# A change to a kernel

A Trainium2 kernel in raw Bass. Each change is traced through the code before it is run; then its result is given, and at the end why.

## The inputs

From the reference program:

~~~python
D_MODEL = 1024
BATCH = 1
SEQ = 512
DEPTH = 1
N_META = 16
HEAD_DIM = 64
SB_HEADS = D_MODEL // (2 * HEAD_DIM)
RW_HEADS = D_MODEL // (2 * HEAD_DIM)
SB_WIDTH = SB_HEADS * HEAD_DIM
RW_WIDTH = RW_HEADS * HEAD_DIM
DECAY_LORA = 64
AAA_LORA = 64
GATE_LORA = 128
RW_SHIFT_WIDTH = 3 * RW_WIDTH + DECAY_LORA + AAA_LORA + GATE_LORA
P_IN = 3 * SB_WIDTH + RW_SHIFT_WIDTH + 2 * D_MODEL
D_FF = -(-8 * D_MODEL // (3 * 256)) * 256
Q_BLOCK = 128
RMS_EPS = 1e-6
GN_EPS = 64e-5
kernel_name = 'hybrid_stickbreak_rwkv7_block'
_drawn_inputs = setup_inputs
def setup_inputs(seed: int = 0) -> dict:
    key = jax.random.key(seed)
    ks = jax.random.split(key, 26)
    nrm = lambda k, shape, s: jax.random.normal(k, shape, jnp.float32) * s
    L = DEPTH
    return {
        'x': nrm(ks[0], (BATCH, SEQ, D_MODEL), 1.0),
        'meta_tokens': nrm(ks[1], (N_META, D_MODEL), 1.0),
        'norm_mix_pre': 1.0 + nrm(ks[2], (L, D_MODEL), 0.05),
        'norm_mix_post': 1.0 + nrm(ks[3], (L, D_MODEL), 0.05),
        'w_in': nrm(ks[4], (L, D_MODEL, P_IN), D_MODEL ** -0.5),
        'rw_shift_mu': jax.random.uniform(ks[5], (L, RW_SHIFT_WIDTH), jnp.float32),
        'rw_decay_up': nrm(ks[6], (L, DECAY_LORA, RW_WIDTH), 0.5 * DECAY_LORA ** -0.5),
        'rw_decay_base': jax.random.uniform(ks[7], (L, RW_WIDTH), jnp.float32, -6.0, -1.0),
        'rw_aaa_up': nrm(ks[8], (L, AAA_LORA, RW_WIDTH), AAA_LORA ** -0.5),
        'rw_aaa_base': nrm(ks[9], (L, RW_WIDTH), 0.1),
        'rw_gate_up': nrm(ks[10], (L, GATE_LORA, RW_WIDTH), GATE_LORA ** -0.5),
        'rw_k_k': 0.85 + nrm(ks[11], (L, RW_WIDTH), 0.1),
        'rw_k_a': 1.0 + nrm(ks[12], (L, RW_WIDTH), 0.1),
        'rw_r_k': nrm(ks[13], (L, RW_HEADS, HEAD_DIM), 0.1),
        'rw_ln_gain': 1.0 + nrm(ks[14], (L, RW_WIDTH), 0.05),
        'rw_ln_bias': nrm(ks[15], (L, RW_WIDTH), 0.02),
        'w_branch_sb': nrm(ks[16], (L, SB_WIDTH, D_MODEL), SB_WIDTH ** -0.5),
        'w_branch_rw': nrm(ks[17], (L, RW_WIDTH, D_MODEL), RW_WIDTH ** -0.5),
        'w_out': nrm(ks[18], (L, D_MODEL, D_MODEL), D_MODEL ** -0.5),
        'norm_ffn_pre': 1.0 + nrm(ks[19], (L, D_MODEL), 0.05),
        'norm_ffn_post': 1.0 + nrm(ks[20], (L, D_MODEL), 0.05),
        'w_ffn_gate': nrm(ks[21], (L, D_MODEL, D_FF), D_MODEL ** -0.5),
        'w_ffn_up': nrm(ks[22], (L, D_MODEL, D_FF), D_MODEL ** -0.5),
        'w_ffn_down': nrm(ks[23], (L, D_FF, D_MODEL), D_FF ** -0.5),
    }
def setup_inputs(seed=0):
    import zlib
    import numpy as np
    out = dict(_drawn_inputs(seed))
    spreads = {}
    factors = {'rw_decay_up': 5.002, 'rw_aaa_base': 2.815, 'rw_ln_bias': 5.548}
    for name, (base, spread) in spreads.items():
        noise = np.random.default_rng([zlib.crc32(name.encode()), seed]).standard_normal(out[name].shape)
        drawn = base * np.exp(spread * noise) if base else spread * noise
        out[name] = __import__('jax').numpy.asarray(drawn.astype(out[name].dtype))
    for name, factor in factors.items():
        out[name] = (out[name] * factor).astype(out[name].dtype)
    return out
~~~

## The kernel

This version passes the check below. Parts that the changes do not touch are left out, as marked.

~~~python
from contextlib import ExitStack
import concourse.bass as bass
from concourse import mybir
F32 = mybir.dt.float32
F32R = mybir.dt.float32r
U8 = mybir.dt.uint8
ALU = mybir.AluOpType
ACT = mybir.ActivationFunctionType
P = 128
D = 1024
SEQ = 512
META = 16
T = META + SEQ
HALF = T // 2
KT = D // P
HD = 64
PAIRS = 4
C = 64
PAD = C - META
NC_ = 1 + SEQ // C
TP = NC_ * C
LEVELS = 6
DFF = 2816
FT = DFF // P
QB = SEQ // P
RMS_EPS = 1e-6
GN_EPS = 64e-5
DEC = 0.6065306597126334
BIG_Z = 40.0
N_ZERO = 3
HIDDEN = -1e30
SQ, SK, SV, RR, RK, RV, XWA, XG, GSB, GRW = 0, 4, 8, 12, 16, 20, 24, 25, 26, 34
V_MU, V_DB, V_AB, V_KK, V_KA, V_RK, V_LG, V_LB = 0, 14, 18, 22, 26, 30, 34, 38
NVEC = 42
K_ID, K_TRI, K_CTRI, K_BLK, K_LT, K_LE, K_IST, K_RST = 0, 128, 256, 384, 512, 576, 640, 704
NK = K_RST + T
NB = LEVELS * C
RAW = 4
SPL = 2
BLOCKS = (4, 0, 1, 2, 3)
ORDER = [("xwa", XWA, 0), ("xg", XG, 0)]
for _p in range(PAIRS):
    ORDER += [("r", RR + _p, _p), ("k", RK + _p, _p), ("v", RV + _p, _p), ("sk", SK + _p, _p)]
ORDER += [("sv", SV + _p, _p) for _p in range(PAIRS)] + [("sq", SQ + _p, _p) for _p in range(PAIRS)]
N_IN = len(ORDER)
AHEAD = 3
MERGE = []
for _j in range(KT + AHEAD):
    if _j >= AHEAD:
        MERGE += [("branch", _j - AHEAD)]
    if _j < KT:
        MERGE += [("gate_sb", _j), ("gate_rw", _j)]
U_MIX = N_IN
U_OUT = U_MIX + 3 * KT
U_FFN = U_OUT + KT
U_DOWN = U_FFN + 2 * FT
N_UNITS = U_DOWN + FT
N_FFN_LOOP = 2 * FT // RAW
assert U_FFN % SPL == 0 and 2 * FT % RAW == 0 and RAW % SPL == 0
PREP_PE = ["decay", "aaa", "norm"]
PREP_ACT = ["sig", "ksq", "aaa", "inc", "inv", "exc", "rnorm"]
PREP_DVE = ["csum", "max", "recip", "kkn", "a", "bneg", "b", "k_a", "kmod", "rk"]
PREP_POOL = ["csum_x", "kk", "chunk", "r", "k"]
BATCHES = [tuple(range(c, min(c + 2, NC_))) for c in range(0, NC_, 2)]
INV_ITEMS = {"A": (["A", "L"], [], ["x0", "aab"], ["ident"]),
             **{f"W{_j}": ([f"W{_j}", f"R{_j - 1}"], [f"w{_j}", f"xt{_j - 1}"], [], []) for _j in range(1, LEVELS)},
             **{f"Y{_j}": ([f"Y{_j}"], [], [f"x{_j}"], []) for _j in range(1, LEVELS)}}
SEQ_ITEMS = {"F": (["F", "RB"], [], ["aak", "ark", "arb"], []),
# ... lines 69 to 75 left out
ATT_ITEMS = {**{f"Q{_j}": ([f"Q{_j}"], [f"z{_j}"], [], [f"m{_j}"] if _j < 4 else []) for _j in range(5)},
             "M": ([], [], ["min1", "min0"], []),
             "E1": ([], ["exp1"], [], []), "E0": ([], ["exp0"], [], []),
             "L1": ([], ["ln1"], ["max1"], []), "L0": ([], ["ln0"], ["max0"], []),
             "H1": ([], [], ["hi1", "lo1"], []), "H0": ([], [], ["hi0", "lo0"], []),
             **{f"C{_j}": ([f"C{_j}"], [], [f"s{_j}"], []) for _j in range(5)},
             "V1": ([], ["w1"], [], []), "V0": ([], ["w0", "wm"], [], []),
             "O": (["O"], ["o"], [], [])}
ITEMS = {"inv": INV_ITEMS, "seq": SEQ_ITEMS, "att": ATT_ITEMS}
POST_ITEMS = {"mean": (["mean0", "mean1"], ["sq0", "sq1"], ["centre0", "centre1"], []),
              "var": (["var0", "var1"], ["root0", "root1"], ["recip0", "recip1"], []),
              "gate": (["gate0", "gate1"], ["gain0", "gain1"], ["norm0", "norm1"], ["bonus0", "bonus1"]),
              "out": ([], ["hi0", "hi1"], ["out0", "out1"], ["lo0", "lo1"])}
LATE = [("osb", 0), ("mean", 0), ("unit", 0), ("unit", 1), ("var", 0), ("mean", 1), ("unit", 2), ("gate", 0),
        ("out", 0), ("unit", 3), ("var", 1), ("unit", 4), ("gate", 1), ("out", 1), ("unit", 5)]
LATE += [("unit", i) for i in range(2 * AHEAD, len(MERGE))]
POST_PE, POST_ACT, POST_DVE, POST_POOL = (
    [("post", r, step) for item, r in LATE if item in POST_ITEMS for step in POST_ITEMS[item][e]] for e in range(4))
OUT_ORDER = (3, 0, 1, 2)
DOWN_ORDER = (2, 3, 0, 1)
HELD = 6
U_HELD = N_UNITS - HELD
def tail_steps(lists):
    return [f"{s}{t - i}" for t in range(QB + len(lists) - 1) for i, steps in enumerate(lists)
            if 0 <= t - i < QB for s in steps]
# ... lines 101 to 104 left out
TAIL_FFN = ["silu", "act", "hi", "lo"]
TAIL_2_ACT = tail_steps([["sq_a", "sq_b", "root"]])
TAIL_2 = tail_steps([["gain_a", "mean_a", "gain_b", "rec", "res_a", "res_b"]])
FFN_AT = len(TAIL_1)
LAST_AT = FFN_AT + FT * len(TAIL_FFN)
def after(steps, n, step):
    return n * len(steps) + steps.index(step) + 1
def mixing_order():
    heads = 2 * PAIRS
    att = [("att", 0, f"Q{j}") for j in range(5)]
    for h in range(heads):
        for s in ("M", "E1", "O-", "E0", "L1", "L0", "H1", "Q0", "H0", "C3", "Q1", "C2", "Q2", "C1", "Q3", "V1",
                  "C0", "Q4", "C4", "V0"):
            if s == "O-":
                att += [("att", h - 1, "O")] if h else []
            elif s[0] == "Q":
                att += [("att", h + 1, s)] if h + 1 < heads else []
            else:
                att += [("att", h, s)]
    att += [("att", heads - 1, "O")]
    inverse = ["A"] + [f"{s}{j}" for j in range(1, LEVELS) for s in ("W", "Y")]
    n = len(inverse)
    lines = {}
    for b, chunks in enumerate(BATCHES):
        for k, item in enumerate(inverse):
            lines.setdefault(n * b + k, []).append(("inv", b, item))
        for e, c in enumerate(chunks):
            for at, item in ((-3, "F"), (-3, "B"), (-2, "T"), (-1, "Z1"), (-1, "Z"), (0, "SA"), (1, "S1"), (1, "S")):
                lot = lines.setdefault(n * (b + 1) + 5 * e + at, [])
                lot.insert(0 if item in ("Z1", "S1") else len(lot), ("seq", c, item))
    rounds = max(lines) + 1
    order = []
    taken = 0
    for r in range(rounds):
        lots = lines[r] + [None]
        for i, lot in enumerate(lots):
            order += [lot] if lot else []
            upto = (len(lots) * r + i + 1) * len(att) // (len(lots) * rounds)
            order += att[taken:max(taken, upto)]
            taken = max(taken, upto)
    return order
MIXING = mixing_order()
LAST_C = NC_ - 1
LEFT_OUT = [("seq", LAST_C, s) for s in ("T0", "T1", "S", "bh", "kh", "decay", "s")]
LEFT_OUT += [("seq", 0, s) for s in ("Z1", "OUT1")]
LEFT_OUT += [("inv", b, s) for b in range(len(BATCHES)) for s in (f"R{LEVELS - 1}",)]
MIX_PE, MIX_ACT, MIX_DVE, MIX_POOL = (
    [(kind, n, step) for kind, n, item in MIXING for step in ITEMS[kind][item][e] if (kind, n, step) not in LEFT_OUT]
    for e in range(4))
def upto(steps, kind, n, step):
    return steps.index((kind, n, step)) + 1
def build(nc, x, meta, w_in, w_sb, w_rw, w_out, w_g, w_u, w_d, decay_up, aaa_up, gate_up,
          vecs, g_mix_pre, g_mix_post, g_ffn_pre, g_ffn_post, kf, kb, out):
    with ExitStack() as ctx:
        def sem(name):
            return ctx.enter_context(nc.semaphore(name))
# ... lines 161 to 163 left out
        def sb(name, shape, dt=F32):
            size = 1
            for n in shape[1:]:
                size *= n
            size *= 1 if dt == U8 else 4
            t = nc.alloc_sbuf_tensor_at(name, shape, dt, offset=cursor[0])
            cursor[0] += (size + 31) // 32 * 32
            assert cursor[0] <= end, (name, cursor[0], end)
            return t
        raw = [sb(f"w_raw{i}", [P, 1024]) for i in range(RAW)]
# ... lines 174 to 188 left out
        h_hi = sb("h_hi", [P, KT, T], F32R)
        h_lo = sb("h_lo", [P, KT, T], F32R)
# ... lines 191 to 239 left out
        def st(name):
            return sb(name, [P, PAIRS, C])
        def batch(name):
            return sb(name, [P, 2, 4, C])
        xt = [batch(f"xt{i}") for i in range(2)]
        aab, xx, ww = (batch(n) for n in ("aab", "x_inv", "w_inv"))
        arb, aak, ark, bh, kh, v_tm, z_st, sa_st, s_st = (
            st(n) for n in ("arb", "aak", "ark", "bh", "kh", "v_tm", "z_st", "sa_st", "s_st"))
        NS = 1280 + SEQ
        zs = [sb(f"scores{i}", [P, NS]) for i in range(2)]
        sp_at = cursor[0]
        sp_ = sb("softplus", [P, NS])
        cursor[0] = sp_at
        sp_lo = sb("softplus_lo", [P, NS], F32R)
        sp_hi = sb("softplus_hi", [P, NS], F32R)
        tri_r = sb("tri_r", [P, 2 * P], F32R)
# ... lines 256 to 258 left out
        sig_t = [sb(f"sig_t{i}", [P, SEQ]) for i in range(2 * AHEAD)]
# ... lines 260 to 271 left out
        def at(offset, name, shape, dt=F32):
            cursor[0] = offset
            return sb(name, shape, dt)
# ... lines 275 to 289 left out
        psum = ctx.enter_context(nc.psum_tensor("psum", [P, 8, 512], F32))
        def bank(b, n=512):
            return psum[:, b, 0:n]
        def both(b):
            return psum[:, b:b + 2, 0:HALF]
        def halves(ap):
            return ap.rearrange("p (a b) -> p a b", a=2)
        def sides(b, c0, m, n=C, n0=0, n1=C):
            return psum[:, b:b + 2, c0:c0 + m * n].rearrange("p b (m n) -> p b m n", n=n)[:, :, :, n0:n1]
        def by_side(ap):
            return ap.rearrange("p (b q) n -> p b q n", b=2)
        def quads(b, n):
            return psum[:, b, 0:PAIRS * n].rearrange("p (q n) -> p q n", q=PAIRS)
# ... lines 303 to 311 left out
        w_split = sem("w_split")
        w_used = sem("w_used")
# ... lines 314 to 333 left out
        mix_zero = sem("mix_zero")
        mix_pe, mix_act, mix_dve, mix_pool = (sem(f"mix_{e}") for e in ("pe", "act", "dve", "pool"))
        post_pe, post_act, post_dve, post_pool = (sem(f"post_{e}") for e in ("pe", "act", "dve", "pool"))
        osb_h = sem("osb_h")
        osb_l = sem("osb_l")
        gate_out = sem("gate_out")
        mrg_dve = sem("merge_dve")
        mrg_hi = sem("merge_hi")
        tail_act = sem("tail_act")
        blocks_done = sem("blocks_done")
        eps_ok = sem("eps_ok")
        res_pool = sem("res_pool")
        tail_dve = sem("tail_dve")
# ... lines 347 to 349 left out
        def tile_of(w, f):
            return w[:, f * P:(f + 1) * P].rearrange("(k p) n -> p k n", p=P)
        def raw3(u, k=KT):
            return raw[u % RAW][:, 0:k * P].rearrange("p (k n) -> p k n", k=k)
        def load_unit(sp, u):
            if u >= RAW:
                sp.wait_ge(w_split, u - RAW + 1)
            if u < U_MIX:
                sp.dma_start(raw3(u), tile_of(w_in, ORDER[u][1])).then_inc(w_in_raw[u % RAW], 16)
            elif u < U_OUT:
                kind, j = MERGE[u - U_MIX]
                if kind == "branch":
                    half = KT // 2
                    sp.dma_start(raw3(u)[:, 0:half], tile_of(w_sb, j)).then_inc(w_in_raw[u % RAW], 16)
                    sp.dma_start(raw3(u)[:, half:KT], tile_of(w_rw, j)).then_inc(w_in_raw[u % RAW], 16)
                else:
                    f = (GSB if kind == "gate_sb" else GRW) + j
                    sp.dma_start(raw3(u), tile_of(w_in, f)).then_inc(w_in_raw[u % RAW], 16)
            elif u < U_FFN:
                k = u - U_OUT
                sp.dma_start(raw[u % RAW][:], w_out[k * P:(k + 1) * P, :]).then_inc(w_in_raw[u % RAW], 16)
            else:
                k = u - U_DOWN
                sp.dma_start(raw[u % RAW][:], w_d[k * P:(k + 1) * P, :]).then_inc(w_in_raw[u % RAW], 16)
        def split(u):
            if U_OUT + SPL <= u < U_FFN:
                return o_hi[u - U_OUT - SPL], o_lo[u - U_OUT - SPL]
            if U_HELD <= u < N_UNITS - SPL:
                return held_hi[u - U_HELD], held_lo[u - U_HELD]
            return w_hi[u % SPL], w_lo[u % SPL]
        def landed(u):
            n = sum(1 + (U_MIX <= v < U_OUT and MERGE[v - U_MIX][0] == "branch")
                    for v in range(u % RAW, u + 1, RAW))
            return 16 * n
        def hi_unit(act, u):
            act.wait_ge(w_in_raw[u % RAW], landed(u))
            if SPL <= u < U_OUT + SPL or U_FFN + SPL <= u < U_HELD:
                act.wait_ge(w_used, u - SPL + 1)
            elif U_FFN <= u < U_FFN + SPL:
                act.wait_ge(w_used, u - KT + 1)
            elif u >= N_UNITS - SPL:
                act.wait_ge(w_used, u - HELD + 1)
            nc.scalar.activation(split(u)[0][:], raw[u % RAW][:], ACT.Copy).then_inc(w_hi_done, 1)
        def lo_unit(dve, u):
            dve.wait_ge(w_hi_done, u + 1)
            hi, lo = split(u)
            nc.vector.tensor_sub(lo[:], raw[u % RAW][:], hi[:].bitcast(F32)).then_inc(w_split, 1)
        def products(u, w0, outs, xh, xl, kts, last=False):
            hi, lo = w_hi[u % SPL], w_lo[u % SPL]
            n = 0
            total = 3 * len(kts)
            for i, k in enumerate(kts):
                for w, xs in ((hi, xh), (hi, xl), (lo, xh)):
                    for o, (c0, c1) in outs:
                        mm = nc.tensor.matmul(o, w[:, (w0 + i) * P:(w0 + i + 1) * P], xs[:, k, c0:c1],
                                              start=(n == 0), stop=(n == total - 1))
                    n += 1
            return mm
        WIDTH = [SEQ - P * j for j in range(QB)] + [SEQ]
        OFF = [sum(WIDTH[:j]) for j in range(QB + 1)]
        KEYS = [(META + P * j, P) for j in range(QB)] + [(0, META)]
        PART = (slice(0, NS // 2), slice(NS // 2, NS))
        IB, SB_ = 0, 2
        CBANK, QBANKS = 4, (5, 6)
        def cols(c):
            return slice(c * C, (c + 1) * C)
        def head(h):
            return slice(h * C, (h + 1) * C)
        def y_of(p):
            return ar[:, 0, p, C:TP]
        @block.sync
        def _(sp):
            sp.dma_start(xb[4][0:META, :], meta).then_inc(x_in[4], 16)
            sp.dma_start(xb[0][:], x[0:P, :]).then_inc(x_in[0], 16)
            sp.dma_start(g_row[:], g_mix_pre.to_broadcast([P, D])).then_inc(gain_in, 16)
            sp.dma_start(ident, kf[:, K_ID:K_ID + P]).then_inc(ident_in, 16)
            for b in range(1, QB):
                sp.dma_start(xb[b][:], x[b * P:(b + 1) * P, :]).then_inc(x_in[b], 16)
            load_unit(sp, 0)
            sp.dma_start(vrow[:], vecs).then_inc(vec_in, 16)
            load_unit(sp, 1)
            for dst, src in ((masks_f[:], kb), (consts[:, K_TRI:NK], kf[:, K_TRI:NK]), (lora[0:64, :], decay_up),
                             (lora[64:P, :], aaa_up), (gup[:], gate_up)):
                sp.dma_start(dst, src).then_inc(const_in, 16)
            for u in range(2, U_FFN):
                load_unit(sp, u)
                if u == U_FFN - 1:
                    sp.wait_ge(w_used, U_OUT)
                    sp.wait_ge(mrg_dve, 4 * KT)
                    for i, g in enumerate((g_mix_post, g_ffn_pre, g_ffn_post)):
                        sp.dma_start(grows[:, i, :], g.to_broadcast([P, D])).then_inc(rows_in, 16)
                    for b in OUT_ORDER:
                        sp.dma_start(resid[:, b, :], x[b * P:(b + 1) * P, :]).then_inc(resid_in, 16)
            with sp.Fori(0, N_FFN_LOOP) as i:
                for s in range(RAW):
                    sp.wait_ge(w_split, i * RAW + (U_FFN + s - RAW + 1))
                    f = i * (RAW // 2) + s // 2
                    w = (w_g, w_u)[s % 2]
# ... lines 448 to 462 left out
            def lo_beside(us):
                for u in us:
                    pool.wait_ge(w_hi_done, u + 1)
                    g.tensor_sub(w_lo[u % SPL][:], raw[u % RAW][:], w_hi[u % SPL][:].bitcast(F32)).then_inc(w_split, 1)
# ... lines 467 to 532 left out
        def gate_no(i):
            kind, j = MERGE[i]
            return 2 * j + (kind == "gate_rw")
        def norm_cols(b):
            return (0, META) if b == 4 else (META + P * b, P)
        @block.scalar
        def _(act):
            s_ = nc.scalar
            def norm_hi(n, width, c0, b=None):
                b = n % 4 if b is None else b
                for h in range(2):
                    act.wait_ge(n_tp, n + h + 1)
                    s_.activation(h_hi[:, 4 * h:4 * h + 4, c0:c0 + width], quads(b + h, width),
                                  ACT.Copy).then_inc(n_hi, 1)
            def square(i):
                b = BLOCKS[i]
                n = META if b == 4 else P
                act.wait_ge(x_in[b], 16)
                s_.activation(xn[b][0:n, :], xb[b][0:n, :], ACT.Square,
                              accum_out=small[0:n, b:b + 1]).then_inc(n_sq, 1)
            def root(i):
                b = BLOCKS[i]
                act.wait_ge(n_dve, 2 * i + 3)
                s_.activation(small[:, 24 + b:25 + b], small[:, 16 + b:17 + b], ACT.Sqrt).then_inc(n_rs, 1)
# ... lines 557 to 627 left out
            for kind, n, s in MIXING:
# ... lines 629 to 636 left out
                if kind == "seq" and s == "T" and c != LAST_C:
                    act.wait_ge(mix_pe, upto(MIX_PE, "seq", c, "T2"))
                    s_.activation(by_side(bh[:]), sides(SB_, 0, 2), ACT.Copy).then_inc(mix_act, 1)
                    s_.activation(by_side(kh[:]), sides(SB_, 128, 2), ACT.Copy).then_inc(mix_act, 1)
                if kind == "seq" and s == "Z":
                    act.wait_ge(mix_pe, upto(MIX_PE, "seq", c, "Z"))
                    s_.activation(by_side(z_st[:]), sides(SB_, 0, 2), ACT.Copy).then_inc(mix_act, 1)
                if kind == "seq" and s == "SA":
                    act.wait_ge(mix_pe, upto(MIX_PE, "seq", c, "SA"))
                    s_.activation(by_side(sa_st[:]), sides(SB_, 0, 2), ACT.Copy).then_inc(mix_act, 1)
                if kind == "seq" and s == "S":
                    act.wait_ge(mix_pe, upto(MIX_PE, "seq", c, "OUT" if c == LAST_C else "S"))
                    s_.activation(by_side(ar[:, 0, :, cols(c)]), sides(SB_, 0, 2), ACT.Copy).then_inc(mix_act, 1)
                if kind == "att":
                    hp, hr = h // 2, h % 2
                    z_h = zs[h % 2]
                    if s[0] == "Q":
                        j = int(s[1])
                        rows = META if j == 4 else P
                        act.wait_ge(mix_pe, upto(MIX_PE, "att", h, s))
                        s_.activation(z_h[0:rows, OFF[j]:OFF[j] + WIDTH[j]], psum[0:rows, QBANKS[j % 2], 0:WIDTH[j]],
                                      ACT.Copy).then_inc(mix_act, 1)
                    if s[0] == "E":
                        act.wait_ge(mix_dve, upto(MIX_DVE, "att", h, f"min{s[1]}"))
                        part = sp_[:, PART[int(s[1])]]
                        s_.activation(part, part, ACT.Exp).then_inc(mix_act, 1)
# ... lines 663 to 681 left out
            for kind, i in LATE:
# ... lines 683 to 706 left out
                                      scale=vcol[:, V_LG + p:V_LG + p + 1]).then_inc(post_act, 1)
                if kind == "out":
                    for q in range(2):
                        act.wait_ge(post_dve, upto(POST_DVE, "post", i, f"out{q}"))
                        s_.activation(orw_hi[:, 2 * i + q, :], yo[q][:], ACT.Copy).then_inc(post_act, 1)
                if kind == "unit":
                    u = U_MIX + i
                    what, j = MERGE[i]
                    act.wait_ge(w_used, u + 1)
                    if what == "branch":
                        hi_unit(act, u + 2)
                        act.wait_ge(mrg_dve, 4 * j + 3)
                        s_.activation(mg_hi[:, j, :], mrg_t[0][:], ACT.Copy).then_inc(mrg_hi, 1)
                    else:
                        n = gate_no(i)
                        if j >= AHEAD:
                            act.wait_ge(mrg_dve, 4 * (j - AHEAD) + 2)
                        s_.activation(sig_t[n % (2 * AHEAD)][:], bank(n % 2), ACT.Sigmoid).then_inc(gate_out, 1)
                        hi_unit(act, u + 2)
            for k in range(KT - 2):
                hi_unit(act, U_OUT + k + 2)
            def tail_root(block, count):
                act.wait_ge(tail_act, count)
                s_.activation(small[:, 16 + block:17 + block], small[:, block:block + 1], ACT.Sqrt,
                              bias=small[:, 6:7], scale=1.0 / D).then_inc(tail_act, 1)
            def tail_square(block, t, count):
                if t < QB - 1:
                    act.wait_ge(blocks_done, t + 1)
                else:
                    act.wait_ge(w_used, U_FFN)
                s_.activation(ztok[block][:], psum[:, 2 * block:2 * block + 2, :], ACT.Square,
                              accum_out=small[:, block:block + 1]).then_inc(tail_act, 1)
                tail_root(block, count)
            act.wait_ge(eps_ok, 1)
            def out_square(n):
                tail_square(OUT_ORDER[n], n, TAIL_1_ACT.index(f"sq{n}") + 1)
            def ffn_square(n):
                b = OUT_ORDER[n]
                act.wait_ge(tail_dve, TAIL_1.index(f"res{n}") + 1)
                s_.activation(ztok[b][:], resid[:, b, :], ACT.Square,
                              accum_out=small[:, b:b + 1]).then_inc(tail_act, 1)
                tail_root(b, TAIL_1_ACT.index(f"sq_f{n}") + 1)
            def out_hi(n):
                norm_hi(10 + 2 * n, P, P * OUT_ORDER[n], 2 * OUT_ORDER[n])
# ... lines 751 to 787 left out
        def _(dve):
            v_ = nc.vector
            def norm_lo(n, width, c0, b=None):
                b = n % 4 if b is None else b
                for h in range(2):
                    dve.wait_ge(n_hi, n + h + 1)
                    v_.tensor_sub(h_lo[:, 4 * h:4 * h + 4, c0:c0 + width], quads(b + h, width),
                                  h_hi[:, 4 * h:4 * h + 4, c0:c0 + width].bitcast(F32)).then_inc(n_lo, 1)
            def mean(i):
                b = BLOCKS[i]
                dve.wait_ge(n_sq, i + 1)
                v_.tensor_scalar(small[:, 8 + b:9 + b], small[:, b:b + 1], 1.0 / D, RMS_EPS,
                                 ALU.mult, ALU.add).then_inc(n_dve, 1)
                dve.wait_ge(n_dve, 2 * i + 2)
                v_.reciprocal(small[:, 16 + b:17 + b], small[:, 8 + b:9 + b]).then_inc(n_dve, 1)
# ... lines 803 to 880 left out
            def sides_of(ap, m):
                return ap.unsqueeze(1).unsqueeze(1).to_broadcast([P, 2, m, ap.shape[1]])
            for kind, n, s in MIXING:
# ... lines 884 to 903 left out
                if kind == "seq" and s == "T":
                    dve.wait_ge(mix_pe, upto(MIX_PE, "seq", c, "T2"))
                    if c != LAST_C:
                        dve.wait_ge(mix_act, upto(MIX_ACT, "seq", c, "kh"))
                    v_.tensor_copy(by_side(v_tm[:]), sides(SB_, 256, 2)).then_inc(mix_dve, 1)
                if kind == "seq" and s == "SA" and c != LAST_C:
                    dve.wait_ge(mix_pe, upto(MIX_PE, "seq", c, "SA"))
                    pcb = pc[:, :, c:c + 1].to_broadcast([P, PAIRS, C])
                    v_.tensor_tensor(z_st[:], s_st[:], pcb, ALU.mult).then_inc(mix_dve, 1)
                if kind == "seq" and s == "S" and c != LAST_C:
                    dve.wait_ge(mix_act, upto(MIX_ACT, "seq", c, "out"))
                    dve.wait_ge(mix_dve, upto(MIX_DVE, "seq", c, "decay"))
                    v_.tensor_tensor(by_side(s_st[:]), sides(SB_, 128, 2), by_side(z_st[:]), ALU.add).then_inc(mix_dve, 1)
                if kind == "att" and s == "M":
                    dve.wait_ge(mix_act, upto(MIX_ACT, "att", h, "z4"))
                    dve.wait_ge(mix_pool, upto(MIX_POOL, "att", h, "m3"))
                    if h:
                        dve.wait_ge(mix_pe, upto(MIX_PE, "att", h - 1, "C4"))
                    for i in (1, 0):
                        v_.tensor_scalar(sp_[:, PART[i]], zs[h % 2][:, PART[i]], BIG_Z, None,
# ... lines 924 to 928 left out
                if kind == "att" and s[0] == "H":
                    part = PART[int(s[1])]
                    dve.wait_ge(mix_dve, upto(MIX_DVE, "att", h, f"max{s[1]}"))
                    v_.tensor_copy(sp_hi[:, part], sp_[:, part]).then_inc(mix_dve, 1)
                    dve.wait_ge(mix_dve, upto(MIX_DVE, "att", h, f"hi{s[1]}"))
# ... lines 934 to 941 left out
            for kind, i in LATE:
# ... lines 943 to 956 left out
                if kind == "out":
                    for q in range(2):
                        dve.wait_ge(post_pool, upto(POST_POOL, "post", i, f"bonus{q}"))
                        dve.wait_ge(post_pe, upto(POST_PE, "post", i, f"gate{q}"))
                        if i:
                            dve.wait_ge(post_pool, upto(POST_POOL, "post", i - 1, f"lo{q}"))
                        v_.tensor_mul(yo[q][:], bank(2 + 2 * i + q), y_of(2 * i + q)).then_inc(post_dve, 1)
                if kind == "unit":
                    u = U_MIX + i
                    what, j = MERGE[i]
                    lo_unit(dve, u + 2)
                    if what == "branch":
                        n = 2 * j
                        dve.wait_ge(w_used, u + 1)
                        dve.wait_ge(gate_out, n + 2)
                        if j:
                            dve.wait_ge(mrg_dve, 4 * j)
                        b = 2 + 2 * (j % 2)
                        v_.tensor_mul(mrg_t[0][:], bank(b), sig_t[n % (2 * AHEAD)][:]).then_inc(mrg_dve, 1)
                        v_.tensor_mul(mrg_t[1][:], bank(b + 1), sig_t[(n + 1) % (2 * AHEAD)][:]).then_inc(mrg_dve, 1)
                        dve.wait_ge(mrg_dve, 4 * j + 2)
                        v_.tensor_add(mrg_t[0][:], mrg_t[0][:], mrg_t[1][:]).then_inc(mrg_dve, 1)
                        dve.wait_ge(mrg_hi, j + 1)
                        v_.tensor_sub(mg_lo[:, j, :], mrg_t[0][:], mg_hi[:, j, :].bitcast(F32)).then_inc(mrg_dve, 1)
            for k in range(KT - 2):
                lo_unit(dve, U_OUT + k + 2)
            def inverse(b, roots):
                dve.wait_ge(tail_act, roots)
                v_.reciprocal(small[:, 24 + b:25 + b], small[:, 16 + b:17 + b]).then_inc(tail_dve, 1)
            def normed(b, row, rec):
                dve.wait_ge(tail_dve, rec)
                v_.scalar_tensor_tensor(ztok[b][:].rearrange("p (a n) -> p a n", a=2), psum[:, 2 * b:2 * b + 2, :],
                                        small[:, 24 + b:25 + b], grows[:, row, :].rearrange("p (a n) -> p a n", a=2),
                                        ALU.mult, ALU.mult).then_inc(tail_dve, 1)
            def add_residual(b, z):
                dve.wait_ge(tail_dve, z)
                v_.tensor_add(resid[:, b, :], resid[:, b, :], ztok[b][:]).then_inc(tail_dve, 1)
            def out_norm(n):
                b = OUT_ORDER[n]
                inverse(b, TAIL_1_ACT.index(f"root{n}") + 1)
                normed(b, 0, TAIL_1.index(f"rec{n}") + 1)
                add_residual(b, TAIL_1.index(f"z{n}") + 1)
            def ffn_norm(n):
                b = OUT_ORDER[n]
                inverse(b, TAIL_1_ACT.index(f"root_f{n}") + 1)
                dve.wait_ge(tail_dve, TAIL_1.index(f"rec_f{n}") + 1)
                v_.scalar_tensor_tensor(ztok[b][:], resid[:, b, :], small[:, 24 + b:25 + b],
                                        grows[:, 1, :], ALU.mult, ALU.mult).then_inc(tail_dve, 1)
            def out_lo(n):
                norm_lo(10 + 2 * n, P, P * OUT_ORDER[n], 2 * OUT_ORDER[n])
# ... lines 1007 to 1061 left out
        def _(pe):
            t_ = nc.tensor
            def norm_transpose(n, src, width, b=None):
                for h in range(2):
                    if b is None and n >= 4:
                        pe.wait_ge(n_lo, n + h - 3)
                    for k in range(4):
                        f = (4 * h + k) * P
                        mm = t_.transpose(quads((n % 4 if b is None else b) + h, width)[:, k, :], src[0:width, f:f + P],
                                          ident[0:width, 0:width])
                    mm.then_inc(n_tp, 1)
# ... lines 1073 to 1133 left out
            def rows(p, hd, moved):
                return head(hd ^ (p // 2 & moved))
            def one(bnk, c0, n, moved, p, term, first, last):
                at, w, m = term
                o0 = c0 + p % 2 * n
                for hd in range(2):
                    k = rows(p, hd, at)
                    mm = t_.matmul(psum[rows(p, hd, moved), bnk + p // 2, o0:o0 + n], w(k, p), m(k, p),
                                   start=first, stop=last, skip_group_check=True)
                return mm
            def heads(bnk, c0, n, moved, terms, opened=0):
                rest = terms[opened:]
                for q in range(2):
                    for i in range(len(terms)):
                        mm = one(bnk, c0, n, moved, q, terms[i], q == 0 and i == 0, i == len(terms) - 1)
                        if i < len(rest):
                            mm = one(bnk, c0, n, moved, 2 + q, rest[i], not opened and q == 0 and i == 0, i == len(rest) - 1)
                return mm
            def opening(bnk, c0, n, moved, term):
                for p in (2, 3):
                    mm = one(bnk, c0, n, moved, p, term, p == 2, False)
                return mm
            def whole(t):
                return lambda k, p: t[k, p, :]
            def identity(k, p):
                return st_id[k, :]
            def of_batch(t, e):
                return lambda k, p: t[k, p // 2, 2 * e + p % 2, :]
            LAST = LEVELS - 1
            pe.wait_ge(tri_ok, 1)
            for kind, n, s in MIXING:
                c = h = n
                if kind == "inv":
                    chunks = BATCHES[n]
                    x_t = xt[n % 2]
                if kind == "inv" and s == "A":
                    if n:
                        pe.wait_ge(mix_dve, upto(MIX_DVE, "inv", n - 1, f"x{LAST}"))
                    for e, c in enumerate(chunks):
                        mm = heads(IB, 2 * C * e, C, 1, [(0, lambda k, p: bt[k, p, cols(c)], lambda k, p: ar[k, 0, p, cols(c)])])
# ... lines 1174 to 1177 left out
                if kind == "inv" and s[0] == "W":
                    j = int(s[1])
                    pe.wait_ge(mix_dve, upto(MIX_DVE, "inv", n, "aab" if j == 1 else f"x{j - 1}"))
                    for e in range(len(chunks)):
                        mm = heads(IB, 2 * C * e, C, 0, [(1, of_batch(aab, e), of_batch(xx, e))])
# ... lines 1183 to 1211 left out
                if kind == "seq" and s == "Z1" and c:
                    pe.wait_ge(mix_dve, upto(MIX_DVE, "seq", c, "v"))
                    opening(SB_, 0, C, 0, (0, a_c, whole(s_st))).then_inc(mix_pe, 1)
                if kind == "seq" and s == "Z":
                    if c:
                        pe.wait_ge(mix_pe, upto(MIX_PE, "seq", c, "Z1"))
                        heads(SB_, 0, C, 0, [(0, a_c, whole(s_st)), (1, whole(aak), whole(v_tm))], opened=1).then_inc(mix_pe, 1)
                    else:
                        pe.wait_ge(mix_dve, upto(MIX_DVE, "seq", c, "v"))
                        heads(SB_, 0, C, 0, [(1, whole(aak), whole(v_tm))]).then_inc(mix_pe, 1)
                if kind == "seq" and s == "SA":
                    b, e = divmod(c, 2)
                    pe.wait_ge(mix_act, upto(MIX_ACT, "seq", c, "z"))
                    pe.wait_ge(mix_dve, upto(MIX_DVE, "inv", b, f"x{LAST}"))
                    heads(SB_, 0, C, 1, [(0, of_batch(xt[b % 2], e), whole(z_st))]).then_inc(mix_pe, 1)
                    if c == LAST_C:
                        products(U_MIX, 0, [(bank(0), (META, T))], h_hi, h_lo, range(KT)).then_inc(w_used, 1)
                if kind == "seq" and s == "S1" and c:
                    pe.wait_ge(mix_act, upto(MIX_ACT, "seq", c, "sa"))
                    opening(SB_, 0, C, 0, (0, whole(s_st), r_c)).then_inc(mix_pe, 1)
                if kind == "seq" and s == "S":
                    late = [(1, whole(v_tm), whole(ark)), (1, whole(sa_st), whole(arb))]
                    if c:
                        pe.wait_ge(mix_pe, upto(MIX_PE, "seq", c, "OUT1"))
                        heads(SB_, 0, C, 0, [(0, whole(s_st), r_c)] + late, opened=1).then_inc(mix_pe, 1)
                    else:
# ... lines 1238 to 1288 left out
            for kind, i in LATE:
# ... lines 1290 to 1292 left out
                if kind == "mean":
                    for q in range(2):
                        if i:
                            pe.wait_ge(post_dve, upto(POST_DVE, "post", i - 1, f"centre{q}"))
                        t_.matmul(bank(4 + q), blk, y_of(2 * i + q), start=True, stop=True).then_inc(post_pe, 1)
                if kind == "var":
                    for q in range(2):
                        pe.wait_ge(post_act, upto(POST_ACT, "post", i, f"sq{q}"))
                        if i:
                            pe.wait_ge(post_act, upto(POST_ACT, "post", i - 1, f"root{q}"))
                        t_.matmul(bank(6 + q), blk, ysq[q][:], start=True, stop=True).then_inc(post_pe, 1)
                if kind == "gate":
                    for q in range(2):
                        if i:
                            pe.wait_ge(post_dve, upto(POST_DVE, "post", i, f"centre{q}"))
                        f0 = (2 * i + q) * P
                        t_.matmul(bank(2 + 2 * i + q), gup[:, f0:f0 + P], sg[:, META:T], start=True, stop=True).then_inc(post_pe, 1)
                if kind == "unit":
                    u = U_MIX + i
                    what, j = MERGE[i]
                    if i == 0:
                        continue
                    pe.wait_ge(w_split, u + 1)
                    if what == "branch":
                        if j == 0:
                            pe.wait_ge(osb_l, 1)
                        if j >= 2:
                            pe.wait_ge(mrg_dve, 4 * (j - 2) + 2)
                        b = 2 + 2 * (j % 2)
                        products(u, 0, [(bank(b), (0, SEQ))], osb_hi, osb_lo, range(PAIRS))
                        if j == 0:
                            pe.wait_ge(post_dve, len(POST_DVE))
                            pe.wait_ge(post_pool, len(POST_POOL))
                        products(u, PAIRS, [(bank(b + 1), (0, SEQ))], orw_hi, orw_lo, range(PAIRS)).then_inc(w_used, 1)
                    else:
                        n = gate_no(i)
                        if n >= 2:
                            pe.wait_ge(gate_out, n - 1)
                        products(u, 0, [(bank(n % 2), (META, T))], h_hi, h_lo, range(KT)).then_inc(w_used, 1)
            def block_products(u, k, b, hi, lo, hs, n):
                wh, wl = split(u)
                for i, (xs, w) in enumerate(((hi, wh), (hi, wl), (lo, wh))):
                    for h in hs:
                        mm = t_.matmul(bank(2 * b + h), xs[:, k, P * b:P * b + P], w[:, 512 * h:512 * h + 512],
                                       start=(k == 0 and i == 0), stop=(k == n - 1 and i == 2))
                return mm
            def activated(k, b):
                if k == 0 and b == 2:
                    pe.wait_ge(tail_dve, FFN_AT + (FT - 2) * len(TAIL_FFN))
                if k == 0 and b == 0:
                    pe.wait_ge(tail_dve, LAST_AT)
            pe.wait_ge(gate_out, 2 * KT)
            def out_block(k, b):
                return block_products(U_OUT + k, k, b, mg_hi, mg_lo, range(2), KT)
            def out_transpose(n):
                pe.wait_ge(tail_dve, TAIL_1.index(f"xn{n}") + 1)
                norm_transpose(10 + 2 * n, ztok[OUT_ORDER[n]][:, :], P, 2 * OUT_ORDER[n])
# ... lines 1350 to 1411 left out
def kernel(**inputs):
# ... lines 1413 to 1428 left out
    args = [nc.dram_tensor(f"in_{n}", v.shape, mybir.dt.from_np(v.dtype), kind="ExternalInput").ap()
            for n, v in arrays.items()]
    out = nc.dram_tensor("out", (SEQ, D), F32, kind="ExternalOutput").ap()
# ... lines 1432 to 1435 left out
~~~

## The check

Each version is built for the chip and then run in the instruction-level simulator with its race detector on. The run must end, and the outputs must be finite and agree with the reference within bounds. A version can fail by a data race, a semaphore race, a deadlock, NaN or inf, wrong values, a read of memory that it has not written, or a refusal by the build. The simulator fills memory that was never written with NaN and refuses most reads of bytes that still belong to an earlier tile.

## Change 1, to the kernel above

~~~diff
--- before.py
+++ after.py
@@ -44,12 +44,10 @@
 ORDER += [("sv", SV + _p, _p) for _p in range(PAIRS)] + [("sq", SQ + _p, _p) for _p in range(PAIRS)]
 N_IN = len(ORDER)
 AHEAD = 3
-MERGE = []
-for _j in range(KT + AHEAD):
-    if _j >= AHEAD:
-        MERGE += [("branch", _j - AHEAD)]
-    if _j < KT:
-        MERGE += [("gate_sb", _j), ("gate_rw", _j)]
+MERGE = [(kind, _j) for _js in (range(AHEAD, KT), range(AHEAD)) for _j in _js for kind in ("gate_sb", "gate_rw")]
+MERGE += [("branch", _j) for _j in range(KT)]
+EARLY = 2 * (KT - AHEAD)
+PIECES = 4
 U_MIX = N_IN
 U_OUT = U_MIX + 3 * KT
 U_FFN = U_OUT + KT
@@ -81,14 +79,16 @@
              **{f"C{_j}": ([f"C{_j}"], [], [f"s{_j}"], []) for _j in range(5)},
              "V1": ([], ["w1"], [], []), "V0": ([], ["w0", "wm"], [], []),
              "O": (["O"], ["o"], [], [])}
-ITEMS = {"inv": INV_ITEMS, "seq": SEQ_ITEMS, "att": ATT_ITEMS}
+GATE_ITEMS = {**{f"G{_j}": ([], [], [], []) for _j in range(PIECES)},
+              "E": ([], [], ["raw"], [])}
+ITEMS = {"inv": INV_ITEMS, "seq": SEQ_ITEMS, "att": ATT_ITEMS, "gate": GATE_ITEMS}
 POST_ITEMS = {"mean": (["mean0", "mean1"], ["sq0", "sq1"], ["centre0", "centre1"], []),
               "var": (["var0", "var1"], ["root0", "root1"], ["recip0", "recip1"], []),
               "gate": (["gate0", "gate1"], ["gain0", "gain1"], ["norm0", "norm1"], ["bonus0", "bonus1"]),
               "out": ([], ["hi0", "hi1"], ["out0", "out1"], ["lo0", "lo1"])}
 LATE = [("osb", 0), ("mean", 0), ("unit", 0), ("unit", 1), ("var", 0), ("mean", 1), ("unit", 2), ("gate", 0),
         ("out", 0), ("unit", 3), ("var", 1), ("unit", 4), ("gate", 1), ("out", 1), ("unit", 5)]
-LATE += [("unit", i) for i in range(2 * AHEAD, len(MERGE))]
+LATE += [("unit", i) for i in range(2 * AHEAD, len(MERGE) - EARLY)]
 POST_PE, POST_ACT, POST_DVE, POST_POOL = (
     [("post", r, step) for item, r in LATE if item in POST_ITEMS for step in POST_ITEMS[item][e]] for e in range(4))
 OUT_ORDER = (3, 0, 1, 2)
@@ -133,8 +133,9 @@
                 lot = lines.setdefault(n * (b + 1) + 5 * e + at, [])
                 lot.insert(0 if item in ("Z1", "S1") else len(lot), ("seq", c, item))
     rounds = max(lines) + 1
+    gates = [("gate", i, item) for i in range(EARLY) for item in GATE_ITEMS]
     order = []
-    taken = 0
+    taken = done = 0
     for r in range(rounds):
         lots = lines[r] + [None]
         for i, lot in enumerate(lots):
@@ -142,6 +143,9 @@
             upto = (len(lots) * r + i + 1) * len(att) // (len(lots) * rounds)
             order += att[taken:max(taken, upto)]
             taken = max(taken, upto)
+        upto = (r + 1) * len(gates) // rounds
+        order += gates[done:upto]
+        done = upto
     return order
 MIXING = mixing_order()
 LAST_C = NC_ - 1
@@ -246,6 +250,7 @@
         arb, aak, ark, bh, kh, v_tm, z_st, sa_st, s_st = (
             st(n) for n in ("arb", "aak", "ark", "bh", "kh", "v_tm", "z_st", "sa_st", "s_st"))
         NS = 1280 + SEQ
+        gate_raw = [sb(f"gate_raw{i}", [P, SEQ]) for i in range(2)]
         zs = [sb(f"scores{i}", [P, NS]) for i in range(2)]
         sp_at = cursor[0]
         sp_ = sb("softplus", [P, NS])
@@ -337,6 +342,8 @@
         osb_h = sem("osb_h")
         osb_l = sem("osb_l")
         gate_out = sem("gate_out")
+        gate_kept = [sem(f"gate_kept{i}") for i in range(2)]
+        gate_back = [sem(f"gate_back{i}") for i in range(2 * AHEAD)]
         mrg_dve = sem("merge_dve")
         mrg_hi = sem("merge_hi")
         tail_act = sem("tail_act")
@@ -410,7 +417,8 @@
         KEYS = [(META + P * j, P) for j in range(QB)] + [(0, META)]
         PART = (slice(0, NS // 2), slice(NS // 2, NS))
         IB, SB_ = 0, 2
-        CBANK, QBANKS = 4, (5, 6)
+        CBANK, QBANKS, GBANK = 4, (5, 6), 7
+        kept = nc.dram_tensor("kept_gates", (EARLY, P, SEQ), F32, kind="Internal").ap()
         def cols(c):
             return slice(c * C, (c + 1) * C)
         def head(h):
@@ -433,6 +441,18 @@
                 sp.dma_start(dst, src).then_inc(const_in, 16)
             for u in range(2, U_FFN):
                 load_unit(sp, u)
+                i = u - U_MIX - 4
+                if 0 <= i < EARLY:
+                    sp.wait_ge(mix_dve, upto(MIX_DVE, "gate", i, "raw"))
+                    sp.dma_start(kept[i], gate_raw[i % 2][:]).then_inc(gate_kept[i % 2], 16)
+                if u < U_OUT and MERGE[u - U_MIX][0] == "branch" and u >= U_MIX and MERGE[u - U_MIX][1] >= AHEAD:
+                    j = MERGE[u - U_MIX][1]
+                    if j == AHEAD:
+                        for i in range(2):
+                            sp.wait_ge(gate_kept[i], 16 * ((EARLY + 1 - i) // 2))
+                    sp.wait_ge(mrg_dve, 4 * (j - AHEAD) + 2)
+                    for n in (2 * j, 2 * j + 1):
+                        sp.dma_start(sig_t[n % (2 * AHEAD)][:], kept[n - 2 * AHEAD]).then_inc(gate_back[n % (2 * AHEAD)], 16)
                 if u == U_FFN - 1:
                     sp.wait_ge(w_used, U_OUT)
                     sp.wait_ge(mrg_dve, 4 * KT)
@@ -647,6 +667,8 @@
                 if kind == "seq" and s == "S":
                     act.wait_ge(mix_pe, upto(MIX_PE, "seq", c, "OUT" if c == LAST_C else "S"))
                     s_.activation(by_side(ar[:, 0, :, cols(c)]), sides(SB_, 0, 2), ACT.Copy).then_inc(mix_act, 1)
+                if kind == "gate" and s == "E":
+                    hi_unit(act, U_MIX + n + 2)
                 if kind == "att":
                     hp, hr = h // 2, h % 2
                     z_h = zs[h % 2]
@@ -710,17 +732,20 @@
                         act.wait_ge(post_dve, upto(POST_DVE, "post", i, f"out{q}"))
                         s_.activation(orw_hi[:, 2 * i + q, :], yo[q][:], ACT.Copy).then_inc(post_act, 1)
                 if kind == "unit":
-                    u = U_MIX + i
-                    what, j = MERGE[i]
+                    u = U_MIX + EARLY + i
+                    what, j = MERGE[EARLY + i]
                     act.wait_ge(w_used, u + 1)
                     if what == "branch":
                         hi_unit(act, u + 2)
+                        for n in (2 * j + 2, 2 * j + 3):
+                            if 2 * AHEAD <= n < 2 * KT:
+                                act.wait_ge(gate_back[n % (2 * AHEAD)], 16 * (n // (2 * AHEAD)))
+                                t = sig_t[n % (2 * AHEAD)][:]
+                                s_.activation(t, t, ACT.Sigmoid).then_inc(gate_out, 1)
                         act.wait_ge(mrg_dve, 4 * j + 3)
                         s_.activation(mg_hi[:, j, :], mrg_t[0][:], ACT.Copy).then_inc(mrg_hi, 1)
                     else:
-                        n = gate_no(i)
-                        if j >= AHEAD:
-                            act.wait_ge(mrg_dve, 4 * (j - AHEAD) + 2)
+                        n = gate_no(EARLY + i)
                         s_.activation(sig_t[n % (2 * AHEAD)][:], bank(n % 2), ACT.Sigmoid).then_inc(gate_out, 1)
                         hi_unit(act, u + 2)
             for k in range(KT - 2):
@@ -914,6 +939,12 @@
                     dve.wait_ge(mix_act, upto(MIX_ACT, "seq", c, "out"))
                     dve.wait_ge(mix_dve, upto(MIX_DVE, "seq", c, "decay"))
                     v_.tensor_tensor(by_side(s_st[:]), sides(SB_, 128, 2), by_side(z_st[:]), ALU.add).then_inc(mix_dve, 1)
+                if kind == "gate" and s == "E":
+                    if n >= 2:
+                        dve.wait_ge(gate_kept[n % 2], 16 * (n // 2))
+                    dve.wait_ge(w_used, U_MIX + n + 1)
+                    v_.tensor_copy(gate_raw[n % 2][:], bank(GBANK)).then_inc(mix_dve, 1)
+                    lo_unit(dve, U_MIX + n + 2)
                 if kind == "att" and s == "M":
                     dve.wait_ge(mix_act, upto(MIX_ACT, "att", h, "z4"))
                     dve.wait_ge(mix_pool, upto(MIX_POOL, "att", h, "m3"))
@@ -962,8 +993,8 @@
                             dve.wait_ge(post_pool, upto(POST_POOL, "post", i - 1, f"lo{q}"))
                         v_.tensor_mul(yo[q][:], bank(2 + 2 * i + q), y_of(2 * i + q)).then_inc(post_dve, 1)
                 if kind == "unit":
-                    u = U_MIX + i
-                    what, j = MERGE[i]
+                    u = U_MIX + EARLY + i
+                    what, j = MERGE[EARLY + i]
                     lo_unit(dve, u + 2)
                     if what == "branch":
                         n = 2 * j
@@ -1159,10 +1190,26 @@
                 return st_id[k, :]
             def of_batch(t, e):
                 return lambda k, p: t[k, p // 2, 2 * e + p % 2, :]
+            def gate_piece(u, j):
+                hi, lo = split(u)
+                for k in range(j * KT // PIECES, (j + 1) * KT // PIECES):
+                    for i, (w, xs) in enumerate(((hi, h_hi), (hi, h_lo), (lo, h_hi))):
+                        mm = t_.matmul(bank(GBANK), w[:, k * P:(k + 1) * P], xs[:, k, META:T],
+                                       start=(k == 0 and i == 0), stop=(k == KT - 1 and i == 2))
+                return mm
             LAST = LEVELS - 1
             pe.wait_ge(tri_ok, 1)
             for kind, n, s in MIXING:
                 c = h = n
+                if kind == "gate" and s[0] == "G":
+                    j = int(s[1])
+                    if j == 0:
+                        pe.wait_ge(w_split, U_MIX + n + 1)
+                        if n:
+                            pe.wait_ge(mix_dve, upto(MIX_DVE, "gate", n - 1, "raw"))
+                    mm = gate_piece(U_MIX + n, j)
+                    if j == PIECES - 1:
+                        mm.then_inc(w_used, 1)
                 if kind == "inv":
                     chunks = BATCHES[n]
                     x_t = xt[n % 2]
@@ -1225,7 +1272,8 @@
                     pe.wait_ge(mix_dve, upto(MIX_DVE, "inv", b, f"x{LAST}"))
                     heads(SB_, 0, C, 1, [(0, of_batch(xt[b % 2], e), whole(z_st))]).then_inc(mix_pe, 1)
                     if c == LAST_C:
-                        products(U_MIX, 0, [(bank(0), (META, T))], h_hi, h_lo, range(KT)).then_inc(w_used, 1)
+                        pe.wait_ge(w_split, U_MIX + EARLY + 1)
+                        products(U_MIX + EARLY, 0, [(bank(0), (META, T))], h_hi, h_lo, range(KT)).then_inc(w_used, 1)
                 if kind == "seq" and s == "S1" and c:
                     pe.wait_ge(mix_act, upto(MIX_ACT, "seq", c, "sa"))
                     opening(SB_, 0, C, 0, (0, whole(s_st), r_c)).then_inc(mix_pe, 1)
@@ -1308,8 +1356,8 @@
                         f0 = (2 * i + q) * P
                         t_.matmul(bank(2 + 2 * i + q), gup[:, f0:f0 + P], sg[:, META:T], start=True, stop=True).then_inc(post_pe, 1)
                 if kind == "unit":
-                    u = U_MIX + i
-                    what, j = MERGE[i]
+                    u = U_MIX + EARLY + i
+                    what, j = MERGE[EARLY + i]
                     if i == 0:
                         continue
                     pe.wait_ge(w_split, u + 1)
@@ -1325,7 +1373,7 @@
                             pe.wait_ge(post_pool, len(POST_POOL))
                         products(u, PAIRS, [(bank(b + 1), (0, SEQ))], orw_hi, orw_lo, range(PAIRS)).then_inc(w_used, 1)
                     else:
-                        n = gate_no(i)
+                        n = gate_no(EARLY + i)
                         if n >= 2:
                             pe.wait_ge(gate_out, n - 1)
                         products(u, 0, [(bank(n % 2), (META, T))], h_hi, h_lo, range(KT)).then_inc(w_used, 1)
~~~

### Trace

1. The diff, hunk by hunk.
 - `MERGE`: gates j=3..7, then j=0..2, then branches 0..7. `EARLY`=10, `PIECES`=4.
 - `GATE_ITEMS`, `LATE`: items G0..G3 and E; late units are 0..13.
 - `mixing_order`: 50 gate items spread over the rounds.
 - `gate_raw`: two [128,512] SBUF tiles.
 - Semaphores `gate_kept` (2) and `gate_back` (6).
 - `GBANK`=7 and DRAM `kept`.
 - Sync: stores to `kept`, loads back into `sig_t`.
 - ACT: `hi_unit` at E; late sigmoids in place.
 - DVE: copy of bank 7 and `lo_unit` at E; late units shifted by EARLY.
 - PE: `gate_piece`, the G items, the SA product on unit U_MIX+EARLY, late units shifted.

2. Numbers. `ORDER` holds 2+16+4+4=26, so U_MIX=26, U_OUT=50, U_FFN=58. `MERGE` holds 24, as before. Early gate i is unit 26+i with gate number n=6+i. Late unit i is unit 36+i: gates 0..5 at i=0..5, branches at i=6..13. `landed` reads the new `MERGE`, so its double counts follow the branches. The Sync test indexes `MERGE[u - U_MIX]` before `u >= U_MIX`; u=2 gives index -24, legal for a list of 24. That closes.

3. Raw and split slots. E_n splits unit 28+n. ACT waits `w_used` >= 27+n, which is gate n's last product, and unit 26+n is the earlier user of that slot. PE's G0 of gate n waits `w_split` 27+n, supplied by E_{n-2} for n>=2. Sync loads unit 28+n after storing gate n-3 and after `w_split` 25+n, both of which are earlier work. n=0: unit 28 needs `w_split` 25. n=9: unit 37 is loaded after `kept[6]`. No cycle appears.

4. Could the `w_split` wait of gate 1 (value 28) be met by DVE's unit 28 rather than by unit 27? Where units 26 and 27 are split is left out. E_0 falls at the end of round 5 (6·50//57=5). Before it DVE runs "M" of head 0, which waits `mix_pool` for m3. A Pool split made ahead of the mixing loop would therefore be finished, and one on DVE would be ordered by the queue. The printed lines show no fault.

5. `gate_raw` and `gate_kept`. E_n with n>=2 waits `gate_kept[n % 2]` >= 16·(n//2): n=2 wants 16 (store 0), n=9 wants 64 (stores 1,3,5,7). Store i waits for gate i's "raw" on `mix_dve`, so two stores never share one semaphore in flight: store 2 follows raw 2, which followed store 0's full 16. The Trainium skill's DMA page warns about sharing in flight, and this chain avoids it.

6. Bank 7 within the gates. G0 of gate n waits for raw n-1, and E_n waits `w_used` 27+n. The group stays open while other matmuls run in other banks; its own `start` comes only at k=0, i=0. The skill's PSUM page clears written-bits only for the bank addressed, so the pieces accumulate. Which bank the "O", "F" and "RB" products use, and which the in-projection uses, is left out. The printed names give 0/1, 2/3, 4 and 5/6 to the mixing.

7. Does every gate finish before the late product at SA of chunk 8? The last line is 11·5+1=56, so `rounds`=57. SA of chunk 8 is in round 55. By the end of round 54, 55·50//57=48 gate items are out: gate 9 has G0, G1 and G2 (items 45..47). G3 is item 48, emitted at the end of round 55; E is emitted in round 56. So unit 36's product comes before G3 of unit 35. It raises `w_used` to 36, and G3 raises it to 37.

8. Consequence: E_9's `dve.wait_ge(w_used, 36)` and ACT's `hi_unit(37)` (also 36) are met by unit 36's product, before G3. Is bank 7 then copied early, or w_hi[1] overwritten while G3 reads it?
 - ACT first. In round 56, before E, it runs "S" of chunk 8 with `act.wait_ge(mix_pe, upto(MIX_PE, "seq", c, "OUT" ...))`. PE issues OUT after G3. The skill's TensorE page states that matmuls start and complete in program order, so G3 is complete. The slot is safe.
 - DVE next. `att` has 5+19+6·20+15+1=160 items; 56·160//57=157 are out by the end of round 55, leaving C4, V0 and O of head 7 for round 56. DVE's s4 at C4 precedes E_9. Its wait is in a left-out line, but it takes PE's C4 result, issued after G3, so a correct s4 waits past G3. Separately, `lo_unit(37)` waits for ACT's hi 37, which is ordered after OUT.
 The count is off by one unit here, but the neighbouring waits cover it.

9. Does SA's new `pe.wait_ge(w_split, 37)` hang? Unit 36 is split at E_8 (item 44), out in round 51 (52·50//57=45). It needs gate 8's product (`w_used` 35) and raw 36, loaded after `kept[5]`. None of these depends on SA or on G3 of gate 9. Closed. Afterwards unit 36 waits `w_used` 37, true only after both.

10. Bank 7 in the late part: `var` writes banks 6 and 7. Before it PE does unit 1 (u=37), which waits `w_split` 38. That is DVE's lo 37, which DVE issues after the raw 9 copy. The skill's PSUM page calls VectorE's queue strict FIFO. Closed.

11. Reload. Sync at u=45 (branch 3) waits both `gate_kept` at 16·5=80, which is all ten stores, then `mrg_dve` >= 2, then loads `sig_t[0]` and `sig_t[1]` from `kept[0]` and `kept[1]` (n=6,7). Branch 0 has read those slots by then. At u=49 (j=7): `mrg_dve` 18, n=14,15 into slots 2 and 3, last read by branch 4. ACT at branch 2 waits `gate_back[0]` >= 16; n=12 wants 32. Each matches the number of loads into the slot.

12. `gate_out`: 6 from the late gates, 8 after branch 2, 16 after branch 6. Branch 3's DVE wait is 2·3+2=8, and PE's later wait is 16. ACT's sigmoid for n=2j+2 needs Sync's trip for branch j+1, which waits DVE branch j-2. ACT branch j's `hi_unit(u+2)` needs a load that follows the waits of Sync's trip u+1, again on branch j-2. No cycle. DVE multiplies after `gate_out`, so it sees the sigmoid and not the raw value.

13. Operands: VectorE reads PSUM and writes fp32 SBUF, ScalarE works in place in SBUF, and the DMAs run SBUF to DRAM and back. All are legal. `gate_raw` takes 4096 bytes per partition; the total cannot be formed, since the layout and overlays are left out. Whether a later overlay lands on `gate_raw` is equally unseen.

14. Weighing. The riskiest new access is E_9's bank 7 copy and unit 37's split, whose `w_used` 36 is met by the wrong product; ACT's OUT wait and DVE's C4 work close it. What remains is unseen: another use of bank 7, and the space for 4 KiB. On the printed lines the forecast is a pass, with a bank 7 race or a space refusal as the remaining risks.

Verdict before the run: it passes the check (chance of passing: 70 in 100).

### Result

The version passed the check. It also gave the right result on a Trainium2 chip.

## Why change 1 passed

A near version failed with a semaphore race:

~~~text
SemaphoreRace: DVE (I-2174) waits for semaphore $153 gate_kept >= 16, which can be met by SP (I-276) (incremented it to 16) and also by SP (I-280) (incremented it to 32): on hardware the wait may pass after either.
~~~

From that version to this one (the hunks that bear on the fault; 2 others are left out):

~~~diff
--- before.py
+++ after.py
@@ -343,6 +343,6 @@
         osb_l = sem("osb_l")
         gate_out = sem("gate_out")
-        gate_kept = sem("gate_kept")
-        gate_back = sem("gate_back")
+        gate_kept = [sem(f"gate_kept{i}") for i in range(2)]
+        gate_back = [sem(f"gate_back{i}") for i in range(2 * AHEAD)]
         mrg_dve = sem("merge_dve")
         mrg_hi = sem("merge_hi")
@@ -445,12 +445,13 @@
                 if 0 <= i < EARLY:
                     sp.wait_ge(mix_dve, upto(MIX_DVE, "gate", i, "raw"))
-                    sp.dma_start(kept[i], gate_raw[i % 2][:]).then_inc(gate_kept, 16)
+                    sp.dma_start(kept[i], gate_raw[i % 2][:]).then_inc(gate_kept[i % 2], 16)
                 if u < U_OUT and MERGE[u - U_MIX][0] == "branch" and u >= U_MIX and MERGE[u - U_MIX][1] >= AHEAD:
                     j = MERGE[u - U_MIX][1]
                     if j == AHEAD:
-                        sp.wait_ge(gate_kept, 16 * EARLY)
+                        for i in range(2):
+                            sp.wait_ge(gate_kept[i], 16 * ((EARLY + 1 - i) // 2))
                     sp.wait_ge(mrg_dve, 4 * (j - AHEAD) + 2)
                     for n in (2 * j, 2 * j + 1):
-                        sp.dma_start(sig_t[n % (2 * AHEAD)][:], kept[n - 2 * AHEAD]).then_inc(gate_back, 16)
+                        sp.dma_start(sig_t[n % (2 * AHEAD)][:], kept[n - 2 * AHEAD]).then_inc(gate_back[n % (2 * AHEAD)], 16)
                 if u == U_FFN - 1:
                     sp.wait_ge(w_used, U_OUT)
@@ -739,5 +740,5 @@
                         for n in (2 * j + 2, 2 * j + 3):
                             if 2 * AHEAD <= n < 2 * KT:
-                                act.wait_ge(gate_back, 16 * (n - 2 * AHEAD + 1))
+                                act.wait_ge(gate_back[n % (2 * AHEAD)], 16 * (n // (2 * AHEAD)))
                                 t = sig_t[n % (2 * AHEAD)][:]
                                 s_.activation(t, t, ACT.Sigmoid).then_inc(gate_out, 1)
@@ -941,6 +942,6 @@
                 if kind == "gate" and s == "E":
                     if n >= 2:
-                        dve.wait_ge(gate_kept, 16 * (n - 1))
-                    dve.wait_ge(mix_pe, upto(MIX_PE, "gate", n, f"G{PIECES - 1}"))
+                        dve.wait_ge(gate_kept[n % 2], 16 * (n // 2))
+                    dve.wait_ge(w_used, U_MIX + n + 1)
                     v_.tensor_copy(gate_raw[n % 2][:], bank(GBANK)).then_inc(mix_dve, 1)
                     lo_unit(dve, U_MIX + n + 2)
~~~

The easiest break is reuse of the two `gate_raw` tiles. E_n overwrites `gate_raw[n % 2]`, so it must know that the store of gate n-2 has finished reading that tile.

Here `dve.wait_ge(gate_kept[n % 2], 16 * (n // 2))` asks this of a semaphore with one DMA in flight. Store 2 needs raw 2, which DVE writes only after `gate_kept[0]` >= 16, so only store 0 can supply that 16.

The near version had one `gate_kept` and waited `16 * (n - 1)`. At n=2 that is 16, yet store 1 needs only raw 1, which waits for no store. Stores 0 and 1 can therefore be in flight together. The message reports this: the wait >= 16 "can be met by SP (I-276)" or "SP (I-280)", likely those two stores. The rule comes from the message; the Trainium skill's DMA page gives the same rule, one semaphore per in-flight slot, because each engine adds its own increments.

`gate_back` had the same shape, with two loads per trip on one semaphore. Now slot 0 is loaded again (n=12) only after `mrg_dve` >= 14, set by branch 3, which needs the sigmoid that waited for `gate_back[0]` >= 16.

The E wait on `w_used` names unit 36's product at n=9, but ACT's OUT wait still places the split of unit 37 after G3, and DVE's s4, whose wait is in a left-out line, should do the same for E_9's copy of bank 7.

The trace in hindsight. The forecast was right. Step 5 decided it: E_2 wants 16 from store 0, E_9 wants 64 from stores 1, 3, 5 and 7, and store 2 follows store 0's full count.

Step 3 is false at n=9 in "which is gate n's last product": `w_used` 36 is reached by unit 36's product, and gate 9's G3 gives 37. Steps 7 and 8 put this right.

Step 4 rested on unseen split lines, step 6 on unseen bank users, and step 8 on the left-out DVE wait before s4. Step 13 could not form the SBUF total. The pass settles the space question, and shows that the race detector found no bank 7 conflict in this program.

To carry over. When a change stores or reloads rotating buffers by DMA, check for each wait whether a later DMA on the same semaphore is ordered neither after that wait nor after the completion of the DMAs that the wait counts; if so, give each slot its own semaphore and count per slot.
